# A change to a kernel

A Trainium2 kernel in raw Bass. Each change is traced through the code before it is run; then its result is given, and at the end why.

## The inputs

From the reference program:

~~~python
D_MODEL = 1024
BATCH = 1
SEQ = 256
DEPTH = 2
N_HEADS = 8
N_KV_HEADS = 2
HEAD_DIM = 64
GQA_GROUP = N_HEADS // N_KV_HEADS
ATTN_WIDTH = N_HEADS * HEAD_DIM
KV_WIDTH = N_KV_HEADS * HEAD_DIM
WINDOW = 128
BLOCK = 128
ROPE_THETA = 500000.0
ROT_DIM = HEAD_DIM // 4
POOL_SIZES = (2, 4, 8, 16)
POOL_WIDTH = D_MODEL // 2
POOL_GROUP = POOL_WIDTH // len(POOL_SIZES)
N_BRANCHES = 2
IN_WIDTH = ATTN_WIDTH + 2 * KV_WIDTH + POOL_WIDTH + N_BRANCHES * D_MODEL
D_FF = 2816
EPS = 1e-6
SSD_D_INNER = D_MODEL
SSD_HEADDIM = 64
SSD_HEADS = SSD_D_INNER // SSD_HEADDIM
SSD_GROUPS = 2
SSD_HPG = SSD_HEADS // SSD_GROUPS
SSD_STATE = 128
SSD_CONV = 4
SSD_CHUNK = 128
SSD_CONV_DIM = SSD_D_INNER + 2 * SSD_GROUPS * SSD_STATE
RET_HEADS = 4
RET_QK_DIM = 128
RET_HEAD_V = D_MODEL // RET_HEADS
RET_CHUNK = 128
ROPE_BASE = 10000.0
ATT_Q_HEADS = 16
ATT_KV_HEADS = 2
ATT_GROUP = ATT_Q_HEADS // ATT_KV_HEADS
ATT_HEAD_DIM = D_MODEL // ATT_Q_HEADS
ATT_BLOCK = 128
REL_BUCKETS = 32
def setup_inputs(seed=0):
    out = dict(first_inputs(seed))
    for name, value in second_inputs(seed + 1).items():
        if name != "x":
            out[name + "_2"] = value
    return out
def setup_inputs(seed=0):
    import zlib
    import numpy as np
    out = dict(_drawn_inputs(seed))
    spreads = {}
    factors = {'b_gate': 5.766, 'attn_sink': 8.0, 'attn_sinks_2': 6.973}
    for name, (base, spread) in spreads.items():
        noise = np.random.default_rng([zlib.crc32(name.encode()), seed]).standard_normal(out[name].shape)
        drawn = base * np.exp(spread * noise) if base else spread * noise
        out[name] = __import__('jax').numpy.asarray(drawn.astype(out[name].dtype))
    for name, factor in factors.items():
        out[name] = (out[name] * factor).astype(out[name].dtype)
    return out
~~~

## The kernel

This version passes the check below. Parts that the changes do not touch are left out, as marked.

~~~python
from contextlib import ExitStack
import numpy as np
import concourse.bass as bass
from concourse import mybir
ALU = mybir.AluOpType
ACT = mybir.ActivationFunctionType
AX = mybir.AxisListType
F32 = mybir.dt.float32
F32R = mybir.dt.float32r
ds = bass.ds
P = 128
EPS = 1e-6
SLOTS = 4
RAWS = 5
UNIT = 2048
# ... lines 16 to 66 left out
    last = {}
# ... lines 68 to 72 left out
        last=last,
# ... lines 74 to 80 left out
def build(nc, a):
    depth, dm, d_ff = a["ffn1_w1"].shape
    kd = dm // P
# ... lines 84 to 101 left out
    with ExitStack() as ctx:
# ... lines 103 to 106 left out
        w_hi = sb("w_hi", [P, SLOTS, UNIT], F32R)
        raw = sb("raw", [P, RAWS, UNIT])
        w_lo = nc.alloc_sbuf_tensor_at("w_lo", [P, RAWS, UNIT], F32R, offset=nc.sbuf_base - RAWS * UNIT * 4)
        h = sb("h", [P, 2, dm])
        xt = sb("xt", [P, kd, 2, 2 * P], F32R)
        xt_hi, xt_lo = xt[:, :, 0, :], xt[:, :, 1, :]
        yt_hi = sb("yt_hi", [P, kd, 2 * P], F32R)
        yt_lo = sb("yt_lo", [P, kd, 2 * P], F32R)
        after = nc.alloc_sbuf_tensor_at("after", [P, 16, 2, P], F32, offset=nc.sbuf_base - 2 * kd * 2 * P * 4)
# ... lines 116 to 180 left out
        S = dict(rows=view(2048, 2, 1536), padded=view(5120, 12, 2 * P + 3), z=view(2048, 2, dm), cb=view(4096, 2, 3 * P),
                 conv=lambda t: view(11776 + 256 * t if t < 10 else 9216 + 256 * (t - 10), 2 * P),
                 skip=view(7168, 2, dm), xdt=view(5120, 2, dm), gate=view(9728, 2, dm), seg=view(11776, 6, 2 * P), scaled=view(13312, dm),
                 y=view(7168, 2, dm))
# ... lines 185 to 197 left out
        raw_loaded = [sem(f"raw_loaded{s}") for s in range(RAWS)]
        hi_split = [sem(f"hi_split{s}") for s in range(SLOTS)]
        unit_split = [sem(f"unit_split{s}") for s in range(SLOTS)]
        unit_used = [sem(f"unit_used{s}") for s in range(SLOTS)]
# ... lines 202 to 280 left out
        def unit_count(pos):
            return pos % SLOTS, pos // SLOTS + 1
        def width(pos):
            return short.get(pos, UNIT)
        def raw_count(pos):
            return pos % RAWS, pos // RAWS + 1
        def used_count(pos, r=1):
# ... lines 288 to 331 left out
        def _(sp):
            def load(pos, parts):
                at, _ = raw_count(pos)
                if pos >= RAWS:
                    slot, n = used_count(pos - RAWS)
# ... lines 337 to 542 left out
                                                        da[:, :, hd:hd + 1].broadcast_to([P, 2, P]), ALU.mult) \
                                    .then_inc(after_ready, 1)
                            pool.wait_ge(mean_ready, mean_count(1, l, "s"))
                            nc.gpsimd.tensor_tensor(rp[:, :], ms[:, 2:4], minus_half[:, 0:2], ALU.pow) \
                                .then_inc(rs_ready, 1)
                        if block:
                            for r in range(2):
                                mean_scale(block, l, "post_" + name, r)
                if not block:
                    for r in range(2):
                        mean_scale(0, depth - 1, "final", r)
        @block_.tensor
        def _(pe):
            for s in range(SLOTS):
                pe.sem_inc(unit_used[s], 2)
            def product(x_hi, x_lo, kt, r, pos, w0, cols, out, start, stop):
                k, w = slice(r * P, (r + 1) * P), slice(w0, w0 + cols)
                hi, lo = w_hi[:, pos % SLOTS, w], w_lo[:, pos % RAWS, w]
                for n, (x, y) in enumerate(((x_hi, hi), (x_hi, lo), (x_lo, hi))):
                    last = nc.tensor.matmul(out, x[:, kt, k], y, start=start and n == 0, stop=stop and n == 2)
                return last
            def transposes(bank, src, c):
                for t in range(2):
                    for r in range(2):
                        last = nc.tensor.transpose(work[bank][:, (2 * t + r) * P:(2 * t + r + 1) * P],
                                                   src[:, r, c + t * P:c + (t + 1) * P], ident[:, :])
                return last
            def turn(block, l, name, src, pairs, wait):
                for i in pairs:
                    bank, n = count("work", block, l, name, i)
                    wait(i)
                    pe.wait_ge(work_read[bank], n)
                    transposes(bank, src, 2 * i * P).then_inc(work_filled[bank], 1)
            def turned(block, l, name, i):
                bank, n = count("work", block, l, name, i)
                pe.wait_ge(work_read[bank], n + 1)
            def turn_h(stage, r):
                banks = turn_banks(stage, r)
                for pair in range(4):
                    if stage and pair % 2 == 0:
                        pe.wait_ge(h_ready, h_count(stage, r, pair // 2))
                    elif pair == 0:
                        pe.wait_ge(x_loaded[r], 16)
                        pe.wait_ge(ident_loaded, 16)
                    for t in range(2):
                        kt = 2 * pair + t
                        last = nc.tensor.transpose(banks[pair][:, t * P:(t + 1) * P], h[:, r, kt * P:(kt + 1) * P],
                                                   ident[:, :])
                    last.then_inc(h_turned, 1)
            def first_chunk(stage, pos, out, early=lambda: None):
                turn_at = 4 if not stage else 7 if stages[stage] == (1, 0, "f1") else 6
                for r in range(2):
                    for q in range(2):
                        slot, n = unit_count(pos + q)
                        if stage or r:
                            pe.wait_ge(unit_split[slot], n + 1)
                        for t in range(4):
                            kt = 4 * q + t
                            if not stage and r == 0 and t == 0:
                                pe.wait_ge(first_split, q + 1)
                            if not stage and r == 0 and t == 2:
                                pe.wait_ge(unit_split[slot], n + 1)
                            if r == 0 and kt == turn_at:
                                turn_h(stage, 1)
                            if kt % 2 == 0:
                                pe.wait_ge(xt_ready, turn_count(stage, r, kt // 2))
                            last = product(xt_hi, xt_lo, kt, r, pos + q, t * 512, 512, out(r), kt == 0, kt == kd - 1)
                        last.then_inc(unit_used[slot], 1)
            def ffn(block, name, l):
                stage = number[block, l, name]
                u = first_unit[block, l, name]
                hidden_before = ffn_count(block, l, name, 4)
                steps_before = ffn_count(block, l, name, steps + 1)
                def gate_up_turned(pos, step, q):
                    slot, n = unit_count(pos + q)
                    pe.wait_ge(unit_split[slot], n + 1)
                    for s in range(2):
                        if q == 0 and step > 1:
                            pe.wait_ge((gate_added, up_added)[s], turned_count(block, l, name, step - 1))
                        elif q == 0 and s:
# ... lines 623 to 637 stand in the diff
                    pe.wait_ge(unit_split[slot], n + 1)
                    if q == 0:
                        pe.wait_ge(up_added, turned_count(block, l, name, steps - 2))
                    for t in range(4):
                        kt = 4 * q + t
                        last = product(xt_hi, xt_lo, kt, r, pos + q, t * 512, 512, work[2 + r],
                                       kt == 0, kt == kd - 1)
                    last.then_inc(unit_used[slot], 1)
                def turn_hidden():
                    pe.wait_ge(hidden_ready, hidden_before + 2)
                    for t in range(2):
                        for r in range(2):
                            last = nc.tensor.transpose(acc[3][:, (2 * t + r) * P:(2 * t + r + 1) * P],
                                                       hid[:, r, t * P:(t + 1) * P], ident[:, :])
                    last.then_inc(hidden_turned, 1)
                def turn_scale():
                    pe.wait_ge(rs_ready, norm_count(block, l, "pre_" + name, 1))
                    for r in range(2):
                        last = nc.tensor.transpose(acc[2][:, r * P:(r + 1) * P], rs[:, r:r + 1].broadcast_to([P, P]),
                                                   ident[:, :])
                    last.then_inc(spread_turned, 1)
                def turn_hidden_row(j, r):
                    pe.wait_ge(hidden_ready, hidden_before + (2 + (r + 1)))
                    if r == 0:
                        pe.wait_ge(hidden_split, steps_before + j)
                    for t in range(2):
                        last = nc.tensor.transpose(work[r][:, t * P:(t + 1) * P], hid[:, r, t * P:(t + 1) * P],
                                                   ident[:, :])
                    last.then_inc(hidden_turned, 1)
                def down_part(pos, r, c, k0, first=False, end=False):
                    slot, n = unit_count(pos)
                    for t in range(2):
                        last = product(yt_hi, yt_lo, k0 + t, r, pos, t * dm + c * half, half,
                                       acc[2 * r + c][:, :], first and t == 0, end and t == 1)
                    return last
                def down(pos, step, r, k0=0, first=False, end=False):
                    slot, n = unit_count(pos)
                    pe.wait_ge(unit_split[slot], n + 1)
                    pe.wait_ge(hidden_split, steps_before + (step + 1 + (r if step == steps - 1 else 0)))
                    last = down_part(pos, r, 0, k0, first, end)
                    if end:
                        last.then_inc(half_summed, 1)
                    down_part(pos, r, 1, k0, first, end).then_inc(unit_used[slot], 1)
                if name == "f1" and l + block == 0:
                    pe.wait_ge(heat_set, 1)
                    for _ in range(48):
                        nc.tensor.matmul(acc[3][:, 0:P], heat[:, :], heat[:, :], start=True, stop=True)
                    turn_h(stage, 0)
                first_chunk(stage, u, lambda r: work[2 + r][:, :])
                for j in range(steps - 2):
                    gate_up_turned(u + 2 + 3 * j, j + 1, 0)
                    if j == 0:
                        turn_hidden()
                        turn_scale()
                    if j == 0 and stage == 0:
                        pe.wait_ge(consts_loaded, 80)
                        nc.tensor.matmul(acc[1][0:16, 0:3 * P], field[0:32, 4096:4112], field[0:32, 4200:4584],
                                         start=True, stop=True).then_inc(table_ready, 1)
                    gate_up_turned(u + 2 + 3 * j, j + 1, 1)
                    if j == 0:
                        pe.wait_ge(spread_ready, ffn_index(block, l, name) + 1)
                    if j == 0 and stage == 0:
                        pe.wait_ge(table_ready, 2)
                    for r in range(2):
                        down(u + 4 + 3 * j, j, r, hidden_slot(j), j == 0)
                j = steps - 2
                for r in range(2):
                    for q in range(2):
                        gate_up_rows(u + 2 + 3 * j, q, r)
                turn_hidden_row(steps - 1, 0)
                down(u + 4 + 3 * j, j, 0)
                turn_hidden_row(steps - 1, 1)
                down(u + 3 * steps - 1, steps - 1, 0, 2, end=True)
                down(u + 4 + 3 * j, j, 1)
                slot, n = unit_count(u + 3 * steps - 1)
                pe.wait_ge(hidden_split, steps_before + (steps + 1))
                at = 3 if stage + 1 == len(stages) else 2 if stages[stage + 1][0] > block else block or name == "f2"
                if at == 0:
                    turn_h(stage + 1, 0)
                down_part(u + 3 * steps - 1, 1, 0, 2, end=True).then_inc(half_summed, 1)
# ... lines 718 to 722 left out
            def part(block, l, name, i, q, pos, r, x, kts=4, cols=512, units=2, turn_name=None):
# ... lines 724 to 728 left out
                for t in range(kts):
                    kt = kts * q + t
                    if turn_name and r == 0 and kt % 2 == 0:
                        turned(block, l, turn_name, kt // 2)
                    last = product(x[0], x[1], kt, r, pos, t * cols, cols, acc[2 * pair + r][:, 0:cols],
                                   kt == 0, q == units - 1 and t == kts - 1)
# ... lines 735 to 739 left out
            def project_out(block, l, pos):
                def rows(c, q, r, turn_name=None):
# ... lines 742 to 747 left out
                    for t in range(4):
                        kt = 4 * q + t
                        if turn_name and kt % 2 == 0:
                            turned(block, l, turn_name, kt // 2)
                        last = product(yt_hi, yt_lo, kt, r, u, t * 512, 512, acc[2 * r + c][:, :], kt == 0, kt == kd - 1)
# ... lines 753 to 767 left out
            def scores(block, l, g, r, q, k):
                cols = P * key_tiles(block, r)
                for i in range(0, 4, 2):
                    banks = [fill(block, l, f"scores{g}{r}", i + s) for s in range(2)]
                    for j in range(2):
                        for s in range(2):
                            half_rows = slice(64 * s, 64 * s + 64)
# ... lines 775 to 781 left out
            def probs_turned(block, l, g, r, e):
                nk = key_tiles(block, r)
                for hp in range(4):
                    bank, filled = fill(block, l, f"probsT{g}{r}", hp)
                    pe.wait_ge(probs_scaled, events(block, l, [8 * n for n in PASSES], 8 * g + 4 * r + hp + 1))
                    for s in range(2):
                        for kt in range(nk):
                            last = nc.tensor.transpose(bank[:, (s * nk + kt) * P:(s * nk + kt + 1) * P],
                                                       e(g, r, hp)[:, s, kt * P:(kt + 1) * P], ident[:, :])
                    last.then_inc(filled, 1)
            def values(block, l, g, r, e, v, kv):
# ... lines 793 to 795 left out
                for i in range(0, 4, 2):
                    for s in range(2):
                        turned(block, l, f"probsT{g}{r}", i + s)
                    for j in range(2):
                        for kt in range(nk):
                            for s in range(2):
                                pT = e(g, r, i + s).rearrange("p s n -> p (s n)")
                                last = nc.tensor.matmul(
                                    acc[2 * pair + i // 2][64 * s:64 * s + 64, j * 256 + r * P:j * 256 + (r + 1) * P],
                                    v[:, kt, kv(i) * 64:kv(i) * 64 + 64], pT[:, (j * nk + kt) * P:(j * nk + kt + 1) * P],
                                    start=kt == 0, stop=kt == nk - 1)
# ... lines 807 to 810 left out
            def mixer1(l):
                m = first_unit[0, l, "m"]
                xt, yt = (xt_hi, xt_lo), (yt_hi, yt_lo)
                upper = (yt_hi[:, 4:8, :], yt_lo[:, 4:8, :])
                pair, _ = count("chunks", 0, l, "q")
                def rows(name, i, q, r):
                    part(0, l, name, i, q, m + {"gate": 5 + 2 * i, "gate_b": 11, "br_p": 13 + i, "br_a": 15 + i}[name] + q, r,
                         upper if name == "br_a" else yt if name == "br_p" else xt, units=1 if name[:2] == "br" else 2)
# ... lines 819 to 822 left out
                project(0, l, "kv", 0, (m + 2,), xt, 8, 256)
                project(0, l, "p", 0, (m + 3, m + 4), xt)
# ... lines 825 to 877 left out
            def mixer2(l):
                m = first_unit[1, l, "m"]
                xt, yt = (xt_hi, xt_lo), (yt_hi, yt_lo)
                def chunk(name, c, first, x=xt, turn_name=None, **kw):
# ... lines 882 to 887 left out
                def half(name, c, q, first, r, x=xt, turn_name=None):
                    part(1, l, name, c, q, m + first + q, r, x, turn_name=turn_name)
                def both(name, c, q, first, x=xt, turn_name=None):
# ... lines 891 to 931 left out
                for i in range(4):
                    r, hp = divmod(i, 2)
                    bank, filled = fill(1, l, "ret", i)
                    for s in range(2):
                        hd = 2 * hp + s
                        turned(1, l, "decay", hd)
                        v = slice(hd * 256, hd * 256 + 256)
# ... lines 939 to 1025 left out
                def weigh(hd):
# ... lines 1027 to 1030 left out
                    c, v = (hd % 8) * 64, slice(hd * 64, hd * 64 + 64)
# ... lines 1032 to 1068 left out
        def _(act):
            def split(pos):
# ... lines 1071 to 1077 left out
                nc.scalar.copy(w_hi[:, slot, 0:n], raw[:, at, 0:n]).then_inc(hi_split[slot], 1)
            def split_half(pos, i):
                c = slice(i * UNIT // 2, (i + 1) * UNIT // 2)
# ... lines 1081 to 1084 left out
                nc.scalar.copy(w_hi[:, pos, c], raw[:, pos, c]).then_inc(hi_split[pos] if i else first_hi, 1)
# ... lines 1086 to 1120 left out
            def turn_hi_rows(stage, r, pairs):
                g = gain(stages[stage][2])
                banks = turn_banks(stage, r)
                for pair in pairs:
                    act.wait_ge(h_turned, turn_count(stage, r, pair))
                    for t in range(2):
                        kt = 2 * pair + t
                        last = nc.scalar.activation(xt_hi[:, kt, r * P:(r + 1) * P],
                                                    banks[pair][:, t * P:(t + 1) * P], ACT.Copy, scale=vec[:, g + kt:g + kt + 1])
# ... lines 1130 to 1293 left out
            def mixer1(l):
# ... lines 1295 to 1302 left out
                take(0, l, "q", 0, m + 1, [(slice(0, 512), lambda r: A["qk"][:, r, 0:512])])
                through(5)
                take(0, l, "kv", 0, m + 2, [(slice(0, P), lambda r: A["qk"][:, r, 512:640]),
                                            (slice(P, 2 * P), lambda r: A["v"][:, r, :])])
                through(6)
                take(0, l, "p", 0, m + 4, [(slice(0, 512), lambda r: A["p"][:, r, :])])
# ... lines 1309 to 1338 left out
            def mixer2(l):
# ... lines 1340 to 1347 left out
                def rows(name, c, last, dst, func=ACT.Copy):
                    take(1, l, name, c, m + last, [(slice(0, 512), lambda r: dst[:, r, c * 512:(c + 1) * 512])], func)
# ... lines 1350 to 1355 left out
                take(1, l, "akv", 0, m + 5, [(slice(0, P), lambda r: B["k"][:, r, :]),
                                             (slice(P, 2 * P), lambda r: B["v"][:, r, :]),
                                             (slice(2 * P, KV), lambda r: dt_x[:, r, :])])
# ... lines 1359 to 1388 left out
                turn_hi(1, l, "turn_r", range(4), yt_hi, 0, [gain("ret") + t for t in range(kd)])
# ... lines 1390 to 1476 left out
                turn_hi(1, l, "turn_s", range(4), yt_hi, 0, [gain("s") + t for t in range(kd)])
# ... lines 1478 to 1492 left out
        def _(dve):
            nc.vector.memset(heat[:, :], 0.0).then_inc(heat_set, 1)
            for s in range(SLOTS):
# ... lines 1496 to 1500 left out
            def split(pos):
# ... lines 1502 to 1507 left out
                nc.vector.tensor_tensor(w_lo[:, at, 0:n], raw[:, at, 0:n], w_hi[:, slot, 0:n].bitcast(F32),
                                        ALU.subtract).then_inc(unit_split[slot], 1)
            def split_half(pos, i):
                c = slice(i * UNIT // 2, (i + 1) * UNIT // 2)
                dve.wait_ge(hi_split[pos] if i else first_hi, 1 if i else pos + 1)
                nc.vector.tensor_tensor(w_lo[:, pos, c], raw[:, pos, c], w_hi[:, pos, c].bitcast(F32),
                                        ALU.subtract).then_inc(unit_split[pos] if i else first_split, 1)
            def turn_lo(block, l, name, pairs, hi, lo, k0, scale):
                for i in pairs:
                    bank, _ = count("work", block, l, name, i)
                    dve.wait_ge(hi_turned, count("split", block, l, name, i)[1])
                    for t in range(2):
                        k = 2 * i + t
                        s = vec[:, scale[k]:scale[k] + 1] if isinstance(scale, list) else scale
                        last = nc.vector.scalar_tensor_tensor(
                            lo[:, k0 + k, :], work[bank][:, t * 256:(t + 1) * 256], s,
                            hi[:, k0 + k, :].bitcast(F32), ALU.mult, ALU.subtract)
                    last.then_inc(work_read[bank], 1)
            def turn_lo_rows(stage, r, pairs):
                g = gain(stages[stage][2])
                banks = turn_banks(stage, r)
                for pair in pairs:
                    dve.wait_ge(xt_hi_ready, turn_count(stage, r, pair))
                    for t in range(2):
                        kt, k = 2 * pair + t, slice(r * P, (r + 1) * P)
                        last = nc.vector.scalar_tensor_tensor(
                            xt_lo[:, kt, k], banks[pair][:, t * P:(t + 1) * P], vec[:, g + kt:g + kt + 1],
                            xt_hi[:, kt, k].bitcast(F32), ALU.mult, ALU.subtract)
# ... lines 1536 to 1624 left out
            def ffn(block, name, l):
# ... lines 1626 to 1650 left out
                def hidden_row(r):
                    dve.wait_ge(hidden_hi, steps_before + (steps + r))
                    k = slice(r * P, (r + 1) * P)
# ... lines 1654 to 1709 left out
            def mask_scores(block, l, g, r, e, by_head, sink):
                cols = P * key_tiles(block, r)
                for hp in range(4):
# ... lines 1713 to 1715 left out
                    nc.vector.scalar_tensor_tensor(
                        piece, work[bank][:, :].rearrange("p (s n) -> p s n", s=2)[:, :, 0:cols], 64 ** -0.5,
                        by_head(r, slice(4 * (hp // 2) + hp % 2, 4 * (hp // 2) + hp % 2 + 3, 2)), ALU.mult, ALU.add).then_inc(work_read[bank], 1)
# ... lines 1719 to 1805 left out
            def mixer2(l):
# ... lines 1807 to 1898 left out
                turn_lo(1, l, "turn_r", range(4), yt_hi, yt_lo, 0, [gain("ret") + t for t in range(kd)])
# ... lines 1900 to 2005 left out
                def carry(g):
                    bank, n = count("work", 1, l, "mid", g)
                    dve.wait_ge(work_filled[bank], n)
                    c = slice(g * 512, (g + 1) * 512)
# ... lines 2010 to 2019 left out
                def skipped(g):
                    pair, _ = count("chunks", 1, l, "ys", g)
                    c = slice(g * 512, (g + 1) * 512)
# ... lines 2023 to 2027 left out
                def outputs(g):
                    c = slice(g * 512, (g + 1) * 512)
# ... lines 2030 to 2064 left out
                turn_lo(1, l, "turn_s", range(4), yt_hi, yt_lo, 0, [gain("s") + t for t in range(kd)])
# ... lines 2066 to 2097 left out
def constants():
# ... lines 2099 to 2104 left out
        return np.ascontiguousarray(both.reshape(2, P, 2, n).transpose(1, 0, 2, 3), dtype=f)
    band = np.where(np.abs(rows[:, None] - rows[None, :]) <= 128, 0.0, -1e30)
    window = np.zeros((4, 2 * P, 2 * P))
    for g, w in enumerate((2, 4, 8, 16)):
        for t in rows:
            lo, hi = max(t - w // 2, 0), min(t + w // 2, 2 * P)
            window[g, lo:hi, t] = 1.0 / (hi - lo)
# ... lines 2112 to 2161 left out
~~~

## The check

Each version is built for the chip and then run in the instruction-level simulator with its race detector on. The run must end, and the outputs must be finite and agree with the reference within bounds. A version can fail by a data race, a semaphore race, a deadlock, NaN or inf, wrong values, a read of memory that it has not written, or a refusal by the build. The simulator fills memory that was never written with NaN and refuses most reads of bytes that still belong to an earlier tile.

## Change 1, to the kernel above

~~~diff
--- before.py
+++ after.py
@@ -623,15 +623,16 @@
                             pe.wait_ge(hidden_ready, hidden_before + 2)
                         for i in range(2):
                             out = work[2 * s + i]
-                            for t in range(4):
-                                kt, w = 4 * q + t, slice(t * 512 + s * 256 + i * P, t * 512 + s * 256 + (i + 1) * P)
-                                hi, lo = w_hi[:, (pos + q) % SLOTS, w], w_lo[:, (pos + q) % RAWS, w]
-                                if kt:
-                                    nc.tensor.matmul(out[:, 0:2 * P], lo, xt[:, kt, 0, :], start=False, stop=False)
-                                last = nc.tensor.matmul(out, hi, xt[:, kt, :, :].rearrange("p a n -> p (a n)"),
-                                                        start=kt == 0, stop=kt == kd - 1)
-                                if not kt:
-                                    nc.tensor.matmul(out[:, 0:2 * P], lo, xt[:, kt, 0, :], start=False, stop=False)
+                            for low in ((False, True) if q == 0 else (True, False)):
+                                for t in range(4):
+                                    kt, w = 4 * q + t, slice(t * 512 + s * 256 + i * P, t * 512 + s * 256 + (i + 1) * P)
+                                    if low:
+                                        last = nc.tensor.matmul(out[:, 0:2 * P], w_lo[:, (pos + q) % RAWS, w],
+                                                                xt[:, kt, 0, :], start=False, stop=False)
+                                    else:
+                                        last = nc.tensor.matmul(out, w_hi[:, (pos + q) % SLOTS, w],
+                                                                xt[:, kt, :, :].rearrange("p a n -> p (a n)"),
+                                                                start=kt == 0, stop=kt == kd - 1)
                         last.then_inc(unit_used[slot], 1)
                 def gate_up_rows(pos, q, r):
                     slot, n = unit_count(pos + q)
~~~

### Trace

**Step 1. The diff, line by line.**
There is one hunk, inside `gate_up_turned(pos, step, q)`.
- The single loop over `t` becomes two passes over `t`, chosen by `low`. The order is `(False, True)` when `q == 0` and `(True, False)` when `q == 1`.
- The names `hi` and `lo` go. Their slices `w_hi[:, (pos + q) % SLOTS, w]` and `w_lo[:, (pos + q) % RAWS, w]` now stand inline.
- `last` is now also assigned by the low product.
- The `if kt` / `if not kt` placing of the low product around the high one goes.
- Touched: PSUM banks `work[0..3]`, SBUF `w_hi`, `w_lo`, `xt`, and `unit_used[slot]` through `last`. No shape, wait or increment count is edited.

**Step 2. Is the set of products the same?**
For one `(q, s, i)` the old loop issued, per `t`, one high product over all of `out` and one low product over `out[:, 0:2 * P]`.
- `q = 0`, new: high for kt 0, 1, 2, 3, then low for kt 0, 1, 2, 3. That is 8 matmuls, as before.
- `q = 1`, new: low for kt 4, 5, 6, 7, then high for kt 4, 5, 6, 7. That is 8 again.

Per bank this gives 16 matmuls. Each kt in 0..7 appears once as `w_hi` times `[xt_hi | xt_lo]` (512 columns) and once as `w_lo` times `xt_hi` (256 columns). The product set is unchanged; only the fp32 addition order moves. With 16 terms per element at most, the shift is rounding-sized.

**Step 3. Where does the accumulation group open?**
The flag is `start=kt == 0` on the high product. It occurs only with `q = 0`, `t = 0`, `low = False`, and the tuple for `q == 0` puts `False` first. So the first matmul into each of `work[0]`, `work[1]`, `work[2]`, `work[3]` in a step is the starting one.

It writes 128 partitions by 512 fp32 columns, which is exactly 2 KiB, one bank. The Trainium skill's PSUM page says a starting matmul clears the written-bits of the bank in the quadrants it writes and then sets them for its outputs. All 512 columns are therefore set after kt = 0.

Question: does any low product with `start=False` reach a bank whose bits or data come from an earlier group? For `q = 0` all four low products follow the start. For `q = 1` the low products come first, but the bank has been open since the `q = 0` call. The old code put the low product of kt = 0 after the high one for the same purpose, and the new order satisfies it for all kt. Had the tuple for `q == 0` been the reverse, the start at kt = 0 would have thrown the low sums away; the printed tuple does not do so.

**Step 4. Does anything disturb the bank between the two calls?**
The caller runs `gate_up_turned(..., 0)`, then for `j == 0` `turn_hidden()`, `turn_scale()` and, only at `stage == 0`, the table matmul, then `gate_up_turned(..., 1)`. The interposed work writes `acc[3]`, `acc[2]` and `acc[1]`, never a `work` bank. For `j >= 1` nothing sits between. So the first access of `q = 1`, a low product into `out[:, 0:256]`, adds to a partial sum left by kt 3. That access is legal on bits that are set, and PE writes to PSUM land in issue order per the same page.

Within one call the banks go in the order `2 * s + i`: s = 0 gives `work[0]`, `work[1]`; s = 1 gives `work[2]`, `work[3]`. Groups live in separate banks, so one group's start cannot clear another's bits.

**Step 5. Where does the group close?**
`stop=kt == kd - 1` with kd = 1024 / 128 = 8 fires on the high product at kt = 7. With `q = 1` the second pass is high, so kt = 7 high is the last matmul issued into the bank. No `start=False` product follows a stop. A `q == 1` order with low last would have put four products behind the stop; the tuple `(True, False)` excludes that.

**Step 6. Does `last` still name the last instruction?**
`last.then_inc(unit_used[slot], 1)` stands after the `i` loop and inside the `s` loop.
- `q = 0`: after i = 1, the last assignment is the low product at t = 3, the final matmul issued.
- `q = 1`: it is the high product at t = 3, again the final one.

If `last` had stayed on the high branch only, the `q = 0` increment would have preceded four reads of `w_lo`, whose bytes a later `load` may overwrite (`load` calls `used_count(pos - RAWS)`). The new low branch does assign `last`, so that release is covered. The TensorE page states that matmuls start and complete in program order, so the increment implies the earlier products' reads are finished. There remain two increments per unit, one per `s`, matching the count from `gate_up_rows` over two `r` and the priming `pe.sem_inc(unit_used[s], 2)`.

**Step 7. Are the operands ready when the order changes?**
Each call begins with `pe.wait_ge(unit_split[slot], n + 1)`, placed before any product. DVE's `split` raises it on the subtraction that writes `w_lo` and reads `w_hi`, so both halves are complete when it is met. Moving a low product earlier, as happens for `q = 1`, still leaves it behind that wait.

`xt` is complete earlier: `first_chunk` waits `xt_ready` through `turn_count(stage, 1, kt // 2)` up to kt = 7 on the same queue.

Sample trips for u = 0:
- j = 0: `pos` = 2. q = 0 reads slot 2, raw 2; q = 1 reads slot 3, raw 3.
- j = 4: `pos` = 14. Slots 2 and 3, raws 4 and 0.
- j = 8, the last since d_ff / 256 = 11 and the loop has 9 trips: `pos` = 26. Slots 2 and 3, raws 1 and 2.

The indices equal the old ones. The widest column is 3 * 512 + 256 + 256 = 2048 = UNIT, in bounds.

**Step 8. Readers of the banks.**
The wait `(gate_added, up_added)[s]` for `q == 0 and step > 1`, and the `elif q == 0 and s` wait, still precede the `i` loop. The first touch of `work[2 * s]` after them is the starting high product, as before. Consumers on the other engines are in left-out lines. The completing increment for each `s` at `q = 1` still follows both banks of that half, so no increment fires earlier relative to the data than it did.

**Step 9. Legality.**
Stationary operands are [128, 128] F32R slices and moving operands are F32R with 256 or 512 columns, both previously issued with the same shapes. No memory is added. No wait is added and no increment is dropped or moved behind a wait, so no new cycle of waits arises.

**Step 10. Weighing.**
No fault was found on any engine. The riskiest new access is the low product at kt = 4 that opens the `q = 1` call with `start=False`. It is closed by the `q == 0` order, whose kt = 0 high product starts the whole bank, and by nothing else writing `work` between the calls. The second risk, the early release of `w_lo`, is closed by `last = nc.tensor.matmul(out[:, 0:2 * P], ...)`. The forecast is that the version passes, with differences at rounding level only.

Verdict before the run: it passes the check (chance of passing: 96 in 100).

### Result

The version passed the check. It also gave the right result on a Trainium2 chip.

## Why change 1 passed

A near version failed with a data race:

~~~text
RaceCondition: Single-core race (core 0)
WRITE(raw) without proper synchronization with prior op READ(w_lo_49) which is PE instruction #141, but this WRITE is only synchronized with PE instructions through #140. The current op is SDMA packets on HWDGE queue of SP (qSPDynamicHW) engines 0,1,2,3,4,5,6,7,8,9,10,11,12,13,14,15 (#24 on engine 0).
Prior Instruction I-1758 :  PE Matmult out=[dt.float32@work_set+1536:[[2048, 128], [1, 256]]] in=[dt.float32r@xt_set:[[4096, 128], [1, 256]], dt.float32r@w_lo_49_set+4480:[[10240, 128], [1, 128]]] start_tensor_calc=False stop_tensor_calc=False tile_size=(128, 128) tile_position=(0, 0) 
[cut]
~~~

From that version to this one:

~~~diff
--- before.py
+++ after.py
@@ -628,6 +628,6 @@
                                     kt, w = 4 * q + t, slice(t * 512 + s * 256 + i * P, t * 512 + s * 256 + (i + 1) * P)
                                     if low:
-                                        nc.tensor.matmul(out[:, 0:2 * P], w_lo[:, (pos + q) % RAWS, w], xt[:, kt, 0, :],
-                                                         start=False, stop=False)
+                                        last = nc.tensor.matmul(out[:, 0:2 * P], w_lo[:, (pos + q) % RAWS, w],
+                                                                xt[:, kt, 0, :], start=False, stop=False)
                                     else:
                                         last = nc.tensor.matmul(out, w_hi[:, (pos + q) % SLOTS, w],
~~~

The easiest place to break was the release of the raw slot. `w_lo` is laid over the bytes of `raw`, and the sync engine's `load` takes its count from `used_count(pos - RAWS)`, likely the `unit_used` increment, before refilling a slot. In the `q == 0` order the low pass comes last, so `last.then_inc(unit_used[slot], 1)` is safe only if `last` is the final low product. The line `last = nc.tensor.matmul(out[:, 0:2 * P], w_lo[...]` makes it so.

In the near version the low product was not assigned, so the increment rode on the high product at t = 3. The message fits this exactly. `work_set+1536` is `work[3]` (s = 1, i = 1), `xt_set` at offset 0 is kt 0, and 4480 = 2 * 2048 + 384 is raw slot 2 with t = 0. PE #141 is thus the first of four low products behind the increment, and the write to `raw` was ordered only through #140.

The deciding rule is in the skill page: matmuls complete in program order, so an increment covers that matmul and earlier ones, not later ones. The sums hold too: `start=kt == 0` sits in the first pass at `q == 0`, and `stop=kt == kd - 1` in the last pass at `q == 1`.

The trace in hindsight. The forecast was right. Step 6 decided it: it saw that without the low-branch assignment the increment "would have preceded four reads of `w_lo`", which the near version's message confirms at the first of the four.

Step 10 is false on one point: it calls the low product at kt = 4 that opens the `q = 1` call a new access, but the old `if kt:` branch already issued that product with `start=False` ahead of the high one. What is new at `q == 1` is only that the low products of kt 5, 6 and 7 move ahead of earlier high products. 

Steps 3 to 5, on the opening and closing of the accumulation group, are supported by the pass and by the correct chip result. The trip count in step 7 rests on `steps` being 11, whose definition is left out. Step 8's consumers and the rest of `load` after `used_count` are also left out; the simulator run found no race there.

To carry over. When matmuls sharing one completion increment are reordered, check for each branch order that the increment hangs on the last matmul issued that reads the released bytes (here `w_lo` over `raw`) or on a later one. Check also that the starting product still comes first in its bank and the stopping one last.
